# Rework of the PV accumulation, its PSUM layout and its evacuation for all three attention groups, with the related scratch tags moved

A Trainium2 kernel in Tile, reviewed for correctness before it was run.

## The reference

~~~python
import math
import jax
import jax.numpy as jnp
from jax import lax
import numpy as np
D_MODEL = 1024
BATCH = 1
SEQ = 512
DEPTH = 2
CTX_LEN = 256
GRID_W = 64
HEAD_DIM = 64
MIX_W = D_MODEL
A_HEADS = D_MODEL // (4 * HEAD_DIM)
A_DK = HEAD_DIM // 2
A_DV = HEAD_DIM
A_W = A_HEADS * HEAD_DIM
B_HEADS = 3 * D_MODEL // (8 * HEAD_DIM)
B_KV_HEADS = 2
B_W = B_HEADS * HEAD_DIM
B_KV_W = B_KV_HEADS * HEAD_DIM
C_HEADS = 3 * D_MODEL // (8 * HEAD_DIM)
C_W = C_HEADS * HEAD_DIM
WIN_H = 8
WIN_W = 16
Q_BLOCK = 128
ROPE_THETA = 10000.0
EPS = 1e-6
SPLIT_SIZES = (A_W, A_W, A_W, A_W, B_W, B_KV_W, B_KV_W, B_W, C_W, C_W, C_W, C_W)
IN_W = sum(SPLIT_SIZES)
kernel_name = 'hybrid_diff_gqa_natten_prefix_dit'
def rms_norm(x, g):
    xf = x.astype(jnp.float32)
    y = xf * lax.rsqrt(jnp.mean(xf * xf, axis=-1, keepdims=True) + EPS)
    return (y * g.astype(jnp.float32)).astype(x.dtype)
def axial_rope(x, row, col):
    d = x.shape[-1]
    nf = d // 4
    inv = ROPE_THETA ** (-jnp.arange(nf, dtype=jnp.float32) / nf)
    ang = jnp.concatenate([row[:, None] * inv, col[:, None] * inv], axis=-1)
    shape = (1, x.shape[1]) + (1,) * (x.ndim - 3) + (d // 2,)
    cos = jnp.cos(ang).reshape(shape)
    sin = jnp.sin(ang).reshape(shape)
    xf = x.astype(jnp.float32)
    x1, x2 = xf[..., : d // 2], xf[..., d // 2:]
    return jnp.concatenate([x1 * cos - x2 * sin, x2 * cos + x1 * sin], axis=-1).astype(x.dtype)
def map_query_blocks(fn, q):
    b, s = q.shape[:2]
    nb = s // Q_BLOCK
    qb = jnp.moveaxis(q.reshape((b, nb, Q_BLOCK) + q.shape[2:]), 1, 0)
    out = lax.map(fn, qb)
    return jnp.moveaxis(out, 0, 1).reshape((b, s) + out.shape[3:])
def diff_attend(q, k, v, lam):
    s = jnp.einsum('bqhmd,bkhmd->bhmqk', q, k).astype(jnp.float32) * (q.shape[-1] ** -0.5)
    p = jax.nn.softmax(s, axis=-1)
    a = (p[:, :, 0] - lam * p[:, :, 1]).astype(v.dtype)
    return jnp.einsum('bhqk,bkhd->bqhd', a, v)
def gqa_attend(q, k, v):
    b, nq, h, d = q.shape
    kvh = k.shape[2]
    qg = q.reshape(b, nq, kvh, h // kvh, d)
    s = jnp.einsum('bqhgd,bkhd->bhgqk', qg, k).astype(jnp.float32) * (d ** -0.5)
    p = jax.nn.softmax(s, axis=-1).astype(v.dtype)
    o = jnp.einsum('bhgqk,bkhd->bqhgd', p, v)
    return o.reshape(b, nq, h * v.shape[-1])
def neighbourhood_attend(q, k, v, k_ctx, v_ctx, rpb, rows):
    b, s, h, d = q.shape
    kh = min(WIN_H, rows)
    kw = WIN_W
    scale = d ** -0.5
    qg = q.reshape(b, rows, GRID_W, h, d)
    kg = k.reshape(b, rows, GRID_W, h, d)
    vg = v.reshape(b, rows, GRID_W, h, d)
    r = jnp.arange(rows)
    cidx = jnp.arange(GRID_W)
    r0 = jnp.clip(r - kh // 2, 0, rows - kh)
    key_rows = r0[:, None] + jnp.arange(kh)
    k_blk = kg[:, key_rows]
    v_blk = vg[:, key_rows]
    c0 = jnp.clip(cidx - kw // 2, 0, GRID_W - kw)
    in_win = (cidx[None, :] >= c0[:, None]) & (cidx[None, :] < c0[:, None] + kw)
    dr = key_rows - r[:, None] + (WIN_H - 1)
    dc = jnp.clip(cidx[None, :] - cidx[:, None] + (WIN_W - 1), 0, 2 * WIN_W - 2)
    bias = rpb[:, dr[:, None, :, None], dc[None, :, None, :]]
    s_nb = jnp.einsum('brqhd,brkwhd->bhrqkw', qg, k_blk).astype(jnp.float32) * scale
    s_nb = s_nb + bias.astype(jnp.float32)[None]
    s_nb = jnp.where(in_win[:, None, :], s_nb, -jnp.inf)
    s_cx = jnp.einsum('brqhd,bchd->bhrqc', qg, k_ctx).astype(jnp.float32) * scale
    n_nb = kh * GRID_W
    sc = jnp.concatenate([s_nb.reshape(b, h, rows, GRID_W, n_nb), s_cx], axis=-1)
    p = jax.nn.softmax(sc, axis=-1).astype(v.dtype)
    p_nb = p[..., :n_nb].reshape(b, h, rows, GRID_W, kh, GRID_W)
    p_cx = p[..., n_nb:]
    o = jnp.einsum('bhrqkw,brkwhd->brqhd', p_nb, v_blk) + jnp.einsum('bhrqc,bchd->brqhd', p_cx, v_ctx)
    return o.reshape(b, s, h * d)
def split_proj(p):
    idx = np.cumsum(SPLIT_SIZES)[:-1].tolist()
    return jnp.split(p, idx, axis=-1)
def setup_inputs(seed: int = 0) -> dict:
    key = jax.random.key(seed)
    ks = jax.random.split(key, 22)
    nrm = jax.random.normal
    f32 = jnp.float32
    return {
        'x': nrm(ks[0], (BATCH, SEQ, D_MODEL), f32),
        'c': nrm(ks[1], (BATCH, D_MODEL), f32),
        'ctx': nrm(ks[2], (BATCH, CTX_LEN, D_MODEL), f32),
        'c_ctx': nrm(ks[3], (D_MODEL,), f32),
        'norm_g': 1.0 + 0.05 * nrm(ks[4], (DEPTH, D_MODEL), f32),
        'w_ada': nrm(ks[5], (DEPTH, D_MODEL, 3 * D_MODEL), f32) * (0.5 * D_MODEL ** -0.5),
        'b_ada': 0.01 * nrm(ks[6], (DEPTH, 3 * D_MODEL), f32),
        'w_in': nrm(ks[7], (DEPTH, D_MODEL, IN_W), f32) * (D_MODEL ** -0.5),
        'w_out': nrm(ks[8], (DEPTH, MIX_W, D_MODEL), f32) * (MIX_W ** -0.5),
        'diff_q_norm': 1.0 + 0.05 * nrm(ks[9], (DEPTH, A_DK), f32),
        'diff_k_norm': 1.0 + 0.05 * nrm(ks[10], (DEPTH, A_DK), f32),
        'lambda_q1': 0.1 * nrm(ks[11], (DEPTH, A_DK), f32),
        'lambda_k1': 0.1 * nrm(ks[12], (DEPTH, A_DK), f32),
        'lambda_q2': 0.1 * nrm(ks[13], (DEPTH, A_DK), f32),
        'lambda_k2': 0.1 * nrm(ks[14], (DEPTH, A_DK), f32),
        'diff_subln': 1.0 + 0.05 * nrm(ks[15], (DEPTH, A_DV), f32),
        'gqa_q_norm': 1.0 + 0.05 * nrm(ks[16], (DEPTH, HEAD_DIM), f32),
        'gqa_k_norm': 1.0 + 0.05 * nrm(ks[17], (DEPTH, HEAD_DIM), f32),
        'nat_q_norm': 1.0 + 0.05 * nrm(ks[18], (DEPTH, HEAD_DIM), f32),
        'nat_k_norm': 1.0 + 0.05 * nrm(ks[19], (DEPTH, HEAD_DIM), f32),
        'nat_rpb': 0.1 * nrm(ks[20], (DEPTH, C_HEADS, 2 * WIN_H - 1, 2 * WIN_W - 1), f32),
    }
def reference(x, c, ctx, c_ctx, norm_g, w_ada, b_ada, w_in, w_out, diff_q_norm, diff_k_norm,
              lambda_q1, lambda_k1, lambda_q2, lambda_k2, diff_subln, gqa_q_norm, gqa_k_norm,
              nat_q_norm, nat_k_norm, nat_rpb):
    b, s, _ = x.shape
    n_ctx = ctx.shape[1]
    rows = s // GRID_W
    t = jnp.arange(s)
    row = (t // GRID_W).astype(jnp.float32)
    col = (t % GRID_W).astype(jnp.float32)
    for l in range(DEPTH):
        lam_init = 0.8 - 0.6 * math.exp(-0.3 * l)
        sh, sc, gt = jnp.split(jax.nn.silu(c) @ w_ada[l] + b_ada[l], 3, axis=-1)
        sh_c, sc_c, gt_c = jnp.split(jax.nn.silu(c_ctx) @ w_ada[l] + b_ada[l], 3, axis=-1)
        h = rms_norm(x, norm_g[l]) * (1 + sc[:, None]) + sh[:, None]
        hc = rms_norm(ctx, norm_g[l]) * (1 + sc_c) + sh_c
        qa, ka, va, ga, qb, kb, vb, gb, qn, kn, vn, gn = split_proj(h @ w_in[l])
        qa_c, ka_c, va_c, ga_c, qb_c, kb_c, vb_c, gb_c, qn_c, kn_c, vn_c, gn_c = split_proj(hc @ w_in[l])
        lam = (jnp.exp(jnp.sum(lambda_q1[l] * lambda_k1[l])) - jnp.exp(jnp.sum(lambda_q2[l] * lambda_k2[l]))
               + lam_init).astype(jnp.float32)
        qa = axial_rope(rms_norm(qa.reshape(b, s, A_HEADS, 2, A_DK), diff_q_norm[l]), row, col)
        ka = axial_rope(rms_norm(ka.reshape(b, s, A_HEADS, 2, A_DK), diff_k_norm[l]), row, col)
        ka_c = rms_norm(ka_c.reshape(b, n_ctx, A_HEADS, 2, A_DK), diff_k_norm[l])
        va_c = va_c.reshape(b, n_ctx, A_HEADS, A_DV)
        ka_all = jnp.concatenate([ka, ka_c], axis=1)
        va_all = jnp.concatenate([va.reshape(b, s, A_HEADS, A_DV), va_c], axis=1)
        oa = map_query_blocks(lambda q_blk: diff_attend(q_blk, ka_all, va_all, lam), qa)
        ya = (rms_norm(oa, diff_subln[l]) * (1 - lam_init)).reshape(b, s, A_W) * jax.nn.silu(ga)
        qb = axial_rope(rms_norm(qb.reshape(b, s, B_HEADS, HEAD_DIM), gqa_q_norm[l]), row, col)
        kb = axial_rope(rms_norm(kb.reshape(b, s, B_KV_HEADS, HEAD_DIM), gqa_k_norm[l]), row, col)
        kb_c = rms_norm(kb_c.reshape(b, n_ctx, B_KV_HEADS, HEAD_DIM), gqa_k_norm[l])
        vb_c = vb_c.reshape(b, n_ctx, B_KV_HEADS, HEAD_DIM)
        kb_all = jnp.concatenate([kb, kb_c], axis=1)
        vb_all = jnp.concatenate([vb.reshape(b, s, B_KV_HEADS, HEAD_DIM), vb_c], axis=1)
        yb = map_query_blocks(lambda q_blk: gqa_attend(q_blk, kb_all, vb_all), qb) * jax.nn.silu(gb)
        qn = rms_norm(qn.reshape(b, s, C_HEADS, HEAD_DIM), nat_q_norm[l])
        kn = rms_norm(kn.reshape(b, s, C_HEADS, HEAD_DIM), nat_k_norm[l])
        kn_c = rms_norm(kn_c.reshape(b, n_ctx, C_HEADS, HEAD_DIM), nat_k_norm[l])
        vn_c = vn_c.reshape(b, n_ctx, C_HEADS, HEAD_DIM)
        yn = neighbourhood_attend(qn, kn, vn.reshape(b, s, C_HEADS, HEAD_DIM), kn_c, vn_c, nat_rpb[l], rows)
        yn = yn * jax.nn.silu(gn)
        y = jnp.concatenate([ya, yb, yn], axis=-1) @ w_out[l]
        if l < DEPTH - 1:
            qa_c = rms_norm(qa_c.reshape(b, n_ctx, A_HEADS, 2, A_DK), diff_q_norm[l])
            oa_c = diff_attend(qa_c, ka_c, va_c, lam)
            ya_c = (rms_norm(oa_c, diff_subln[l]) * (1 - lam_init)).reshape(b, n_ctx, A_W) * jax.nn.silu(ga_c)
            qb_c = rms_norm(qb_c.reshape(b, n_ctx, B_HEADS, HEAD_DIM), gqa_q_norm[l])
            yb_c = gqa_attend(qb_c, kb_c, vb_c) * jax.nn.silu(gb_c)
            qn_c = rms_norm(qn_c.reshape(b, n_ctx, C_HEADS, HEAD_DIM), nat_q_norm[l])
            yn_c = gqa_attend(qn_c, kn_c, vn_c) * jax.nn.silu(gn_c)
            ctx = ctx + gt_c * (jnp.concatenate([ya_c, yb_c, yn_c], axis=-1) @ w_out[l])
        x = x + gt[:, None] * y
    return x
_drawn_inputs = setup_inputs
def setup_inputs(seed=0):
    import zlib
    import numpy as np
    out = dict(_drawn_inputs(seed))
    spreads = {}
    factors = {'norm_g': 8.0,
     'b_ada': 8.0,
     'diff_q_norm': 8.0,
     'diff_k_norm': 8.0,
     'lambda_q1': 8.0,
     'lambda_k1': 8.0,
     'lambda_q2': 8.0,
     'lambda_k2': 8.0,
     'diff_subln': 8.0,
     'gqa_q_norm': 8.0,
     'gqa_k_norm': 8.0,
     'nat_q_norm': 8.0,
     'nat_k_norm': 8.0,
     'nat_rpb': 8.0}
    for name, (base, spread) in spreads.items():
        noise = np.random.default_rng([zlib.crc32(name.encode()), seed]).standard_normal(out[name].shape)
        drawn = base * np.exp(spread * noise) if base else spread * noise
        out[name] = jnp.asarray(drawn.astype(out[name].dtype))
    for name, factor in factors.items():
        out[name] = (out[name] * factor).astype(out[name].dtype)
    return out
~~~

## The kernel before

This version passed the check below.

Parts that the change does not touch are left out, as marked.

~~~python
import math
from contextlib import ExitStack
import concourse.bass as bass
import concourse.tile as tile
from concourse import mybir
from concourse.masks import make_identity
from concourse._compat import with_exitstack
F32 = mybir.dt.float32
F32R = mybir.dt.float32r
F16 = mybir.dt.float16
U32 = mybir.dt.uint32
I32 = mybir.dt.int32
AF = mybir.ActivationFunctionType
ALU = mybir.AluOpType
AX = mybir.AxisListType
PSUM = bass.MemoryType.PSUM
DRAM = bass.MemoryType.DRAM
EPS = 1e-6
LN_P = 15.0 * math.log(2.0)
QS = 2.0 ** -14
DEPTH = 2
D = 1024
KT = 8
NL = 512
NT = 768
RAWB = 3
HLB = 6
NSM = 512
BT = 6 * 256 + 6 * 192 + 256
REST = {"C": 7}
AK = [[6, 2, 0, 2], [0, 1, 0, 2]]
VSHARE = {"HA": (0, 1), "H": (0, 1), "G": (1, 1), "T": (1, 4), "HC": (1, 8)}
# ... lines 33 to 39 left out
class WStream:
    def __init__(self, nc, pool, pieces, share):
        self.share = share
        self.nc, self.pool, self.pieces = nc, pool, pieces
# ... lines 44 to 46 left out
    def _load(self):
        i = self.nload
        raw = self.pool.tile([128, 768], F32, tag="raw", bufs=RAWB, name="raw")
# ... lines 50 to 55 left out
    def _split(self):
# ... lines 57 to 59 left out
        if kind == "w":
            kts = self.pieces[i][2]
            hi = self.pool.tile([128, 768], F32R, tag="whi", bufs=HLB, name="whi")[:, : kts * n]
            lo = self.pool.tile([128, 768], F32R, tag="wlo", bufs=HLB, name="wlo")[:, : kts * n]
# ... lines 64 to 88 left out
def tile_hybrid_block(ctx: ExitStack, tc: tile.TileContext, xT_d, cT_d, ng_d, w_ada, bT_d, w_in, w_out,
                      small_d, rope_d, btab_d, out):
    nc = tc.nc
    pool = ctx.enter_context(tc.tile_pool(name="sb", bufs=1))
    psS = ctx.enter_context(tc.tile_pool(name="psS", bufs=2, space=PSUM))
    psP = ctx.enter_context(tc.tile_pool(name="psP", bufs=2, space=PSUM))
    psV = ctx.enter_context(tc.tile_pool(name="psV", bufs=2, space=PSUM))
    dram = ctx.enter_context(tc.tile_pool(name="dr", bufs=1, space=DRAM))
    V, A, G, PE, SP = nc.vector, nc.scalar, nc.gpsimd, nc.tensor, nc.sync
    share = Share(nc)
    def sb(shape, dt=F32, tag="", bufs=1):
        return pool.tile(shape, dt, tag=tag, bufs=bufs, name=tag)
# ... lines 101 to 118 left out
    o_d = [dram.tile([NT, D], F32, name=f"o_d{i}") for i in range(DEPTH)]
    g_d = [dram.tile([NT, D], F32, name=f"g_d{i}") for i in range(DEPTH)]
    part_d = dram.tile([128, KT, NT], F32, name="part_d")
    x1_d = dram.tile([128, KT, NL], F32, name="x1_d")
# ... lines 123 to 138 left out
    SW = (NL, NT - NL)
# ... lines 140 to 145 left out
    def new_mods(l):
        mods[l] = (sb([128, KT, 2], F32, "mA", 2), sb([128, KT, 2], F32, "mB", 2), sb([128, KT, 2], F32, "mG", 2))
    def ada_load(l, bs, spare=False):
        ts = []
        for b in bs:
# ... lines 151 to 160 left out
    def ada_pair(load):
# ... lines 162 to 164 left out
        ps = psV.tile([128, 512], F32, tag="pv", name="ada")
        for i in range(2):
            for r in range(2):
                for g in range(4):
                    PE.matmul(ps[32 * g:32 * g + 32, 128 * i:128 * i + 128], lhsT=cS[:, 4 * r + g, :],
                              rhs=ts[2 * i + r][:, g, :], start=(r == 0), stop=(r == 1), tile_position=(0, 32 * g))
        t = sb([128, 256], F32, "tb", 2)
        V.tensor_copy(t, ps[:, 0:256])
        for i in range(2):
            PE.matmul(ps[:, 256 + 2 * i:258 + 2 * i], lhsT=t[:, 128 * i:128 * i + 128], rhs=sel, start=True, stop=True)
        for i, b in enumerate(bs):
            w, kt = divmod(b, 8)
# ... lines 177 to 183 left out
    def ada_blocks(blocks):
# ... lines 185 to 194 left out
        for i, (l, b) in enumerate(blocks):
# ... lines 196 to 198 left out
            ps = (psV if share.phase == "1" else psP).tile([128, 512], F32, tag="pv" if share.phase == "1" else "p",
                                                           name="ada")
            for r in range(2):
                for g in range(4):
                    PE.matmul(ps[32 * g:32 * g + 32, 0:128], lhsT=cS[:, 4 * r + g, :], rhs=ts[r][:, g, :],
                              start=(r == 0), stop=(r == 1), tile_position=(0, 32 * g))
            if i + 1 < len(blocks):
                nxt = prio(-100)(load)(*blocks[i + 1])
            t = sb([128, 128], F32, "adt", 1)
            V.tensor_copy(t, ps[:, 0:128])
            src = ps[:, 128:130]
            PE.matmul(src, lhsT=t, rhs=sel, start=True, stop=True)
            w, kt = divmod(b, 8)
            if w == 1:
# ... lines 213 to 221 left out
    CH = {
        "a0": ([(256, 384)], 384), "a1": ([(640, 128), (0, 256)], 384),
        "b0": ([(1408, 256)], 256), "b1": ([(1024, 384)], 384),
        "c0": ([(2432, 384)], 384), "c1": ([(2816, 384)], 384), "c2": ([(2048, 384)], 384),
        "ga": ([(768, 256)], 256), "gb": ([(1664, 384)], 384), "gn": ([(3200, 384)], 384),
    }
    FA = ["b0", "b1", "gb"]
    FB = ["c0", "c1", "c2", "gn"]
    FC = ["y", "o"]
    YE = 2
    F1 = ["a1", "ga"]
    ORDER = [c for c in ["a0"] + F1 + FA + FB + FC if c in CH]
    VCOL = {"a0": (256, 384), "a1": (0, 128), "b0": (128, 256), "c1": (0, 384)}
# ... lines 235 to 243 left out
    OKT = {"ab": [(0, 3), (3, 2)], "n": [(5, 3)]}
    pieces, pidx = [], {}
    for l in range(DEPTH):
        for c in ORDER:
            cols, n = CH[c]
            pidx[l, c] = []
            for q in range(4):
                srcs, off = [], 0
                for c0, w in cols:
                    srcs.append((w_in[l, 256 * q:256 * q + 256, c0:c0 + w].rearrange("(k p) n -> p k n", p=128),
                                 off, w))
                    off += w
                pidx[l, c].append(len(pieces))
                pieces.append(("w", n, 2, srcs) + ((v_norm(l, c, q),) if c in VCOL else ()))
        for part in ("ab", "n"):
            for oc in range(4):
                pidx[l, part, oc] = []
                for k0, nk in OKT[part]:
                    src = w_out[l, 128 * k0:128 * k0 + 128 * nk, 256 * oc:256 * oc + 256].rearrange(
                        "(k p) n -> p k n", p=128)
                    pidx[l, part, oc].append(len(pieces))
                    pieces.append(("w", 256, nk, [(src, 0, 256)]))
    W = WStream(nc, pool, pieces, share)
    lc = {}
    def pow2(dst, src):
        V.tensor_single_scalar(dst.bitcast(U32), src.bitcast(U32), 0x7F800000, op=ALU.bitwise_and)
    def layer_consts(l):
        sm = sb([128, NSM], F32, "tA", 1)
        SP.dma_start(out=sm, in_=small_d[l:l + 1, :].broadcast_to([128, NSM]))
        rp = sb([128, 384], F32, "xn", 5).rearrange("p (j d) -> p j d", d=96)
        SP.dma_start(out=rp, in_=rope_d)
        dq, dk, gq, gk, nq, nk = (sm[:, a:b] for a, b in
                                  ((0, 32), (32, 64), (64, 128), (128, 192), (192, 256), (256, 320)))
        lq1, lk1, lq2, lk2 = (sm[:, 320 + 32 * i:352 + 32 * i] for i in range(4))
        sub = sm[:, 448:512]
        c = {}
        gn = sb([128, 64], F32, "gnk")
        V.tensor_tensor(out=gn, in0=nq, in1=nk, op=ALU.mult)
        mx = sb([128, 8], F32, "gmx")
        for i, g in enumerate((dq, dk, gq, gk, gn)):
            V.tensor_reduce(out=mx[:, i:i + 1], in_=g, axis=AX.X, op=ALU.max, apply_absolute_value=True)
        pw = sb([128, 8], F32, "gpw")
        pow2(pw[:, 0:5], mx[:, 0:5])
        V.tensor_single_scalar(pw[:, 0:5], pw[:, 0:5], 1.0, op=ALU.max)
        ip = sb([128, 8], F32, "gip")
        V.reciprocal(ip[:, 0:5], pw[:, 0:5])
        sc = sb([128, 8], F32, "gsc", 2)
        V.tensor_scalar(out=sc[:, 0:2], in0=pw[:, 0:4:2], scalar1=2.0 ** -26, scalar2=None, op0=ALU.mult)
        V.tensor_tensor(out=sc[:, 0:2], in0=sc[:, 0:2], in1=pw[:, 1:4:2], op=ALU.mult)
        V.tensor_scalar(out=sc[:, 1:2], in0=sc[:, 1:2], scalar1=2.0, scalar2=None, op0=ALU.mult)
        V.tensor_scalar(out=sc[:, 2:3], in0=pw[:, 4:5], scalar1=2.0 ** -25, scalar2=None, op0=ALU.mult)
        V.tensor_scalar(out=sc[:, 3:6], in0=sc[:, 0:3], scalar1=-1.0, scalar2=None, op0=ALU.mult)
        V.reciprocal(sc[:, 6:7], sc[:, 2:3])
        c["sc"] = {"A": sc[:, 0:1], "B": sc[:, 1:2], "C": sc[:, 2:3]}
        c["nsc"] = {"A": sc[:, 3:4], "B": sc[:, 4:5], "C": sc[:, 5:6]}
# ... lines 299 to 308 left out
        for grp, d, off in (("A", 32, 0), ("B", 64, 32)):
            h = d // 2
            cos, sin = rp[:, :, off:off + h], rp[:, :, off + h:off + d]
            for w in "qk":
                g = c["g"][grp + w]
                t1 = sb([128, 4, d], F32, f"t1{grp}{w}")
                t2 = sb([128, 4, d], F32, f"t2{grp}{w}")
                g1 = g[:, 0:h].unsqueeze(1).to_broadcast([128, 4, h])
                g2 = g[:, h:d].unsqueeze(1).to_broadcast([128, 4, h])
                G.tensor_tensor(out=t1[:, :, 0:h], in0=cos, in1=g1, op=ALU.mult)
                G.tensor_tensor(out=t1[:, :, h:d], in0=cos, in1=g2, op=ALU.mult)
# ... lines 320 to 325 left out
        for i, (a, b) in enumerate(((lq1, lk1), (lq2, lk2))):
            V.tensor_tensor(out=lt, in0=a, in1=b, op=ALU.mult)
            V.tensor_reduce(out=lm[:, i:i + 1], in_=lt, axis=AX.X, op=ALU.add)
        A.activation(out=lm[:, 2:4], in_=lm[:, 0:2], func=AF.Exp)
        V.tensor_tensor(out=lm[:, 4:5], in0=lm[:, 3:4], in1=lm[:, 2:3], op=ALU.subtract)
        V.tensor_scalar(out=lm[:, 4:5], in0=lm[:, 4:5], scalar1=-li, scalar2=None, op0=ALU.add)
        c["nlam"] = lm[:, 4:5]
        V.tensor_reduce(out=lm[:, 5:6], in_=lm[:, 4:5], axis=AX.X, op=ALU.max, apply_absolute_value=True)
        V.tensor_scalar(out=lm[:, 5:6], in0=lm[:, 5:6], scalar1=1.0, scalar2=None, op0=ALU.add)
        pow2(lm[:, 5:6], lm[:, 5:6])
# ... lines 336 to 345 left out
    def norm_finish(st_, pst=None):
        acc = nbuf["t"][:, 0:NT]
        rs = nbuf["t"][:, NT:2 * NT]
        js = range(4) if st_ == 0 else range(4, 6)
        n = len(js)
        c0, w = 128 * js[0], 128 * n
        if pst is None:
            ps = psV.tile([128, 512], F32, tag="pv", name="ssq")
            for i, j in enumerate(js):
                PE.matmul(ps[:, i:i + 1], lhsT=acc[:, 128 * j:128 * j + 128], rhs=colD, start=True, stop=True)
        else:
            ps = pst[:, js[0]:js[0] + n]
        r = rsqrt(ps[:, 0:n], n, 1.0, EPS)
        ps = psV.tile([128, 512], F32, tag="pv", name="rsb")
        for i, j in enumerate(js):
            PE.matmul(ps[:, 128 * i:128 * i + 128], lhsT=r[:, i:i + 1].to_broadcast([128, 128]), rhs=ident,
                      start=True, stop=True)
        A.copy(out=rs[:, c0:c0 + w], in_=ps[:, 0:w])
        return rs[:, c0:c0 + w]
    def norm_both():
        acc = nbuf["t"][:, 0:NT]
        rs = nbuf["t"][:, NT:2 * NT]
        ps = psV.tile([128, 512], F32, tag="pv", name="ssq")
        for j in range(6):
            PE.matmul(ps[:, j:j + 1], lhsT=acc[:, 128 * j:128 * j + 128], rhs=colD, start=True, stop=True)
        r = rsqrt(ps[:, 0:6], 6, 1.0, EPS)
        for st_, js in ((0, range(4)), (1, range(4, 6))):
            ps = psP.tile([128, 512], F32, tag="p", name="rsb")
            for i, j in enumerate(js):
                PE.matmul(ps[:, 128 * i:128 * i + 128], lhsT=r[:, j:j + 1].to_broadcast([128, 128]), rhs=ident,
                          start=True, stop=True)
            A.copy(out=rs[:, 128 * js[0]:128 * js[-1] + 128], in_=ps[:, 0:128 * len(js)])
        return rs[:, 0:NL], rs[:, NL:NT]
    def build_h(l, st_, kt, x, rs):
# ... lines 380 to 389 left out
    NH = {"A": 8, "B": 6, "C": 6}
    NV = {"A": 4, "B": 2, "C": 6}
    def open_group(l, g):
# ... lines 393 to 399 left out
        G.memset(s["V"][:, :, :, 0:1], 1.0)
    def bc(ap, shape):
        return ap.to_broadcast(shape)
    batch = {}
# ... lines 404 to 481 left out
    def v_scale(l, c):
        a = vn[l, c]
        V.tensor_reduce(out=a[:, 4:5], in_=a[:, 0:4], axis=AX.X, op=ALU.add)
        ps = (psV if c == "a0" else psP).tile([128, 512], F32, tag="pv" if c == "a0" else "p", name="vb")
# ... lines 486 to 496 left out
    def h_bound(l):
# ... lines 498 to 503 left out
        ps = (psP if l else psV).tile([128, 512], F32, tag="p" if l else "pv", name="hb")
# ... lines 505 to 531 left out
    GCOL = {"ga": (0, 256), "gb": (256, 384), "gn": (640, 384)}
# ... lines 533 to 543 left out
    def y_turn(pool_, o, f0, n, j, spans):
        k0, nk = f0 // 128, n // 128
        ps = pool_.tile([128, 512], F32, tag="p" if pool_ is psP else "pv", name="yt")
# ... lines 547 to 560 left out
    def y_pair(l, j):
        ps = psP.tile([128, 512], F32, tag="p", name="yt")
# ... lines 563 to 603 left out
    def proj_first(l, c, groups, before):
        open_group(l, c[0].upper())
        n = CH[c][1]
        for gi, js in enumerate(groups):
            accs = []
            for x, j in enumerate(js):
                if x > 1 or gi:
                    if x % 2 == 0:
                        t = psS.tile([128, 1024], F32, tag="s", name="projs")
                    accs.append(t[:, 512 * (x % 2):512 * (x % 2) + n])
                else:
                    accs.append(psP.tile([128, 512], F32, tag="p", name="proj")[:, 0:n])
# ... lines 616 to 627 left out
    def proj(l, chunks):
        for c in chunks:
# ... lines 630 to 632 left out
            for j, n in tl:
                last = j == tl[-1][0]
                ps = psP.tile([128, 512], F32, tag="p", name="proj")
# ... lines 636 to 648 left out
    def units(l, g):
# ... lines 650 to 653 left out
        if l == 0:
            for j in (4, 5):
                if g == "A":
                    cs += [dict(g=g, j=j, lat=False, segs=[2 * h, 2 * h + 1]) for h in range(4)]
                else:
                    cs += [dict(g=g, j=j, lat=False, segs=[3 * i, 3 * i + 2, 3 * i + 1]) for i in range(2)]
        return cs + us if g == "C" else us + cs
    def blocks_of(g, hd):
        if g == "A":
            return hd, 8 + hd, None, None
        if g == "B":
            kv = hd // 3
            b, k1, k2, par = 2 * (hd % 3) + kv, 6 + kv, 8, kv
        else:
            b, k1, k2, par = hd, 6 + hd, 12 + hd // 2, hd % 2
        return b, k1, k2, slice(64 * par, 64 * par + 64)
    def qk_mm(g, ps, hd, q, nq, k, w):
        s = st[g]
        b, k1, k2, r = blocks_of(g, hd)
        (qp, q0), (kp, k0) = q, k
        Q, K = s[qp], s[kp]
        PE.matmul(ps, lhsT=Q[:, b, q0:q0 + nq], rhs=K[:, k1, k0:k0 + w], start=True, stop=r is None)
        if r is not None:
            PE.matmul(ps, lhsT=Q[r, b, q0:q0 + nq], rhs=K[r, k2, k0:k0 + w], start=False, stop=True)
    acc = {}
    @prio(-400)
    def stage_S(l, u, i=0):
        g, j, segs = u["g"], u["j"], u["segs"]
        if g == "C" and u["lat"]:
            if u["segs"][0] % 2 == 0:
                acc["sc"] = psS.tile([128, 1024], F32, tag="s", name="sc")
            ps = acc["sc"][:, 512 * (u["segs"][0] % 2):512 * (u["segs"][0] % 2) + 512]
        else:
            ps = psS.tile([128, 1024], F32, tag="s", name="sc")
        u["ps", i] = ps
        hd = segs[i]
        if not u["lat"]:
            u["w"] = 256
            for i, hd in enumerate(segs):
                qk_mm(g, ps[:, 256 * i:256 * i + 256], hd, ("C", 128 * (j - 4)), 128, ("C", 0), 256)
        elif g != "C":
            u["w"] = 768
            qk_mm(g, ps[:, 0:512], hd, ("L", 128 * j), 128, ("L", 0), 512)
            qk_mm(g, ps[:, 512:768], hd, ("L", 128 * j), 128, ("C", 0), 256)
        elif j < 3:
            u["w"] = 512
            qk_mm(g, ps[:, 0:256], hd, ("L", 128 * j), 128, ("L", 128 * j), 256)
            qk_mm(g, ps[:, 256:512], hd, ("L", 128 * j), 128, ("C", 0), 256)
        else:
            u["w"] = 384
            qk_mm(g, ps[0:64, 0:128], hd, ("L", 384), 64, ("L", 384), 128)
            qk_mm(g, ps[64:128, 0:128], hd, ("L", 448), 64, ("L", 0), 128)
            qk_mm(g, ps[:, 128:384], hd, ("L", 384), 128, ("C", 0), 256)
    def alone(u):
        return u["g"] == "A" and u["lat"]
    def stage_M(l, u, i=0):
        ps, w, ns = u["ps", i], u["w"], 1 if alone(u) else len(u["segs"])
        mx = sb([128, 4], F32, "mx", 8)
        nb = sb([128, 4], F32, "nb", 8)
        if u["g"] == "C" and u["lat"]:
            bt = st["bt"]
            hd = u["segs"][0]
            z = 6 * 256 + 6 * 192
            if u["j"] < 3:
                o0, h = 256 * hd, 256
            else:
                o0, h = 6 * 256 + 192 * hd, 192
            b2 = bass.AP(tensor=bt.tensor, offset=bt.offset + o0, ap=[list(bt.ap[0]), [z - o0, 2], [1, h]])
            v = ps[:, 0:w].rearrange("p (a b) -> p a b", a=2)
            V.tensor_tensor_reduce(out=v, in0=v, in1=b2, scale=1.0, scalar=-3.0e38, op0=ALU.add, op1=ALU.max,
                                   accum_out=mx[:, 0:1])
        else:
            V.tensor_reduce(out=mx[:, 0:ns], in_=ps[:, 0:w * ns].rearrange("p (a b) -> p a b", b=w), axis=AX.X,
                            op=ALU.max)
        V.tensor_scalar(out=nb[:, 0:ns], in0=mx[:, 0:ns], scalar1=lc[l]["nsc"][u["g"]],
                        scalar2=lc[l]["lnp"] if u["g"] == "A" else LN_P, op0=ALU.mult,
                        op1=ALU.add)
        u["nb", i] = nb
    def stage_E(l, u, i=0):
        w = u["w"]
        p = sb([128, 768], F32, "p32", 3)
        if u["g"] == "A" and u["segs"][i] == 0:
            acc["dn", u["j"]] = sb([128, 2, 8], F32, "dn", 3)
        for x in [0] if alone(u) else range(len(u["segs"])):
            hd = u["segs"][i + x]
            kw = dict(accum_out=acc["dn", u["j"]][:, hd % 2, hd // 2:hd // 2 + 1]) if u["g"] == "A" else {}
            A.activation(out=p[:, w * x:w * x + w], in_=u["ps", i][:, w * x:w * x + w], func=AF.Exp,
                         bias=u["nb", i][:, x:x + 1], scale=lc[l]["sc"][u["g"]], **kw)
        u["p", i] = p
    def stage_H(l, u, lo_eng):
        hl = sb([128, 1536], F16, "hl", 4)
        if u["g"] == "A":
            n, h = u["w"], u["segs"][0] // 2
            den = acc["dn", u["j"]]
            p0 = u["p", 0][:, 0:n]
            p = u["p", 1][:, 0:n] if u["lat"] else u["p", 0][:, n:2 * n]
            k = den[:, 1, 4 + h:5 + h]
            V.reciprocal(k, den[:, 1, h:h + 1])
            V.scalar_tensor_tensor(out=k, in0=den[:, 0, h:h + 1], scalar=lc[l]["nlam"], in1=k, op0=ALU.mult,
                                   op1=ALU.mult)
            V.scalar_tensor_tensor(out=p, in0=p, scalar=k, in1=p0, op0=ALU.mult, op1=ALU.add)
        else:
            n = u["w"] * len(u["segs"])
            p = u["p", 0][:, 0:n]
        A.copy(out=hl[:, 0:n], in_=p)
        lo_eng.tensor_tensor(out=hl[:, n:2 * n], in0=p, in1=hl[:, 0:n], op=ALU.subtract)
        pt = sb([128, 12, 128], F16, "pt", 4)
        SP.dma_start_transpose(out=pt[:, 0:n // 64, :], in_=hl[:, 0:2 * n])
        u["pt"] = pt
    def stage_PV(l, u):
        g, j, segs, w = u["g"], u["j"], u["segs"], u["w"]
        s = st[g]
        pt = u["pt"]
        if g == "A":
            segs = segs[:1]
        nb = w * len(segs) // 128
        for i, hd in enumerate(segs):
            if g == "A":
                sl, vh, width = hd // 2, hd // 2, 4
            else:
                sl, vh, width = hd % 3, (hd // 3 if g == "B" else hd), 3
            if sl == 0:
                acc["pv"] = psV.tile([128, 512], F32, tag="pv", name="pv")
            c0, nc0 = (1, 128) if g == "A" else (0, 129)
            po = acc["pv"][:, (nc0 + 1) // 2 * 2 * sl:][:, 0:nc0]
            V_ = s["V"][:, :, vh, :]
            if not u["lat"]:
                blocks = [(2 * i, 4, None), (2 * i + 1, 5, None)]
            elif g != "C":
                blocks = [(b, b, None) for b in range(6)]
            elif j < 3:
                blocks = [(2, 4, None), (3, 5, None), (0, j, None), (1, j + 1, None)]
            else:
                blocks = [(1, 4, None), (2, 5, None), (0, 3, 0), (0, 0, 64)]
            first = True
            for x, (b, vt, half) in enumerate(blocks):
                last = x == len(blocks) - 1
                r = slice(0, 128) if half is None else slice(half, half + 64)
                stop = last or half == 0
                PE.matmul(po[r, :], lhsT=pt[:, b, r], rhs=V_[:, vt, c0:129], start=first, stop=False)
                PE.matmul(po[r, 0:65 - c0], lhsT=pt[:, nb + b, r], rhs=V_[:, vt, c0:65], start=False, stop=stop)
                first = False
            if (sl == width - 1) if len(segs) == 1 else (i == len(segs) - 1):
                pv_evac(l, u, g, j, hd // width if g != "A" else 0, width, acc["pv"])
    def pv_evac(l, u, g, j, idx, width, ps):
        s = st[g]
        if g == "A":
            tA = sb([128, 512], F32, "tA", 1)
            tv, sq = (tA[:, a:a + 256].rearrange("p (h d) -> p h d", d=64) for a in (0, 256))
            V.tensor_reduce(out=tv, in_=bass.AP(tensor=ps.tensor, offset=ps.offset,
                                                ap=[list(ps.ap[0]), [128, 4], [1, 64], [64, 2]]),
                            axis=AX.X, op=ALU.add)
            o = sb([128, 384], F32, "o", 2)
            ov = o[:, 0:256].rearrange("p (h d) -> p h d", d=64)
            r = acc["dn", j][:, 0, 4:8]
            V.reciprocal(r, acc["dn", j][:, 0, 0:4])
            V.tensor_tensor(out=r, in0=r, in1=s["cA"], op=ALU.mult)
            V.tensor_tensor(out=ov, in0=tv, in1=bc(r.unsqueeze(2), [128, 4, 64]), op=ALU.mult)
            G.tensor_tensor(out=sq, in0=ov, in1=ov, op=ALU.mult)
            ss = sb([128, 4], F32, "ssA", 4)
            V.tensor_reduce(out=ss, in_=sq, axis=AX.X, op=ALU.add)
            ss = rsqrt(ss, 4, 1.0 / 64, EPS, "rsA", 2)
            V.tensor_tensor(out=ov, in0=ov, in1=bc(ss.unsqueeze(2), [128, 4, 64]), op=ALU.mult)
            G.tensor_tensor(out=ov, in0=ov, in1=bc(lc[l]["sub"].unsqueeze(1), [128, 4, 64]), op=ALU.mult)
            share("G").tensor_tensor(out=o[:, 0:256], in0=o[:, 0:256], in1=acc["g", j], op=ALU.mult)
            SP.dma_start(out=o_d[l][128 * j:128 * j + 128, 0:256], in_=o[:, 0:256])
            return
        v = ps[:, 0:130 * width].rearrange("p (h c) -> p h c", c=130)
        den = v[:, :, 0:1]
        two = bass.AP(tensor=ps.tensor, offset=ps.offset + 1,
                      ap=[list(ps.ap[0]), [130, width], [1, 64], [64, 2]])
        if idx == 0:
            acc["o"] = sb([128, 384], F32, "o", 2)
        o = acc["o"]
        ov = o[:, 192 * idx:192 * idx + 192].rearrange("p (h d) -> p h d", d=64)
        V.tensor_reduce(out=ov, in_=two, axis=AX.X, op=ALU.add)
        r = sb([128, 4], F32, "rB", 6)
        V.reciprocal(r[:, 0:3], den.rearrange("p h c -> p (h c)"))
        V.tensor_scalar(out=r[:, 0:3], in0=r[:, 0:3], scalar1=s["si2"], scalar2=None, op0=ALU.mult)
        V.tensor_tensor(out=ov, in0=ov, in1=bc(r[:, 0:3].unsqueeze(2), [128, 3, 64]), op=ALU.mult)
        if idx == 1:
            share("G").tensor_tensor(out=o, in0=o, in1=acc["g", j], op=ALU.mult)
            if g == "B" and st.get("y") != l:
                SP.dma_start(out=o_d[l][128 * j:128 * j + 128, 256:640], in_=o)
                return
            if g == "B":
                y_turn(psV, o, 256, 384, j, [(0, 128, 128 * (j % 4))])
                turned.add((l, g, j))
                return
            if j > 3:
                spans = [(0, 128, 128 * (j - 4))]
            elif j < 3:
                spans = [(0, 128, 128 * j + 64)]
            else:
                spans = [(0, 64, 448), (64, 64, 0)]
            y_turn(psV, o, 640, 384, j, spans)
            turned.add((l, g, j))
    turned = set()
    def gate_load(l, g, j):
        f0, n = GCOL["ga" if g == "A" else "gb" if g == "B" else "gn"]
        t = sb([128, 384], F32, "gt", 2)[:, 0:n]
        if g == "C" and j == 3:
            SP.dma_start(out=t[0:64], in_=g_d[l][448:512, 640:1024])
            SP.dma_start(out=t[64:128], in_=g_d[l][0:64, 640:1024])
        else:
            r0 = 128 * j + (64 if g == "C" and j < 3 else 0)
            SP.dma_start(out=t, in_=g_d[l][r0:r0 + 128, f0:f0 + n])
        acc["g", j] = t
    def attn(l, g):
        us = units(l, g)
        n = len(us)
        if g == "A":
            cA = sb([128, 4], F32, "cA", 1)
# ... lines 867 to 875 left out
        LAG, HLAG = 4, 1
        late = []
        for x in range(n + LAG):
            if x >= LAG:
                k = x - LAG + 1
                if k == n or us[k]["j"] != us[x - LAG]["j"]:
                    while late and late[0] == us[x - LAG]["j"] and any(t not in gates for t in gate_tiles(l, g, late[0])):
                        st["pump"]()
            if x < n:
                if us[x]["segs"][0] == 0:
                    late.append(us[x]["j"])
                pair = g == "C" and us[x]["lat"]
                if alone(us[x]):
                    for i in range(2):
# ... lines 890 to 895 left out
                elif x % 2 == 0:
                    for f_ in (stage_S, stage_M, stage_E):
                        f_(l, us[x])
                        f_(l, us[x + 1])
            while late and all(t in gates for t in gate_tiles(l, g, late[0])):
                gate_load(l, g, late.pop(0))
            if HLAG <= x < n + HLAG:
                stage_H(l, us[x - HLAG], share("H"))
            if x >= LAG:
                stage_PV(l, us[x - LAG])
# ... lines 906 to 909 left out
    def n_quanta(l, chunks):
        return sum(4 * len(tiles_of(l, c)) if c in CH else (6 if l == 0 else 4) * 2 if c == "y" else
                   8 if c == "n" else 8 * (4 if l == 0 else 2) for c in chunks)
    def fill(l, toks):
# ... lines 914 to 934 left out
    def both(l, g, chunks, lead=0):
        share.phase = g
        f = fill(l, chunks)
        nf = n_quanta(l, chunks)
        na = len(units(l, g)) + 4
        for _ in range(lead):
            next(f, None)
# ... lines 942 to 946 left out
        for x, _ in enumerate(attn(l, g)):
            want = min(nf, lead + (nf - lead - REST.get(g, 0)) * (x + 1) // (na - (YE if g == "B" else 0)))
            while done[0] < want:
                next(f, None)
                done[0] += 1
            if g == "B" and done[0] >= nf and st.get("y") != l:
                run(f)
                open_y(l)
                st["y"] = l
        run(f)
    def out_mm(ps, l, part, oc, b, st_, done):
        w = SW[st_]
        kts = [(i, k0 + k, k) for i, (k0, nk) in zip(pidx[l, part, oc], OKT[part]) for k in range(nk)]
        for x, (i, kt, k) in enumerate(kts):
            hi, lo = W.hl[i]
            yh, yl = yT["h"][st_][:, kt, :], yT["l"][st_][:, kt, :]
            wh, wl = (t[:, k, 128 * b:128 * b + 128] for t in (hi, lo))
            PE.matmul(ps[:, 0:w], lhsT=wh, rhs=yh, start=(x == 0), stop=False)
            PE.matmul(ps[:, 0:w], lhsT=wh, rhs=yl, start=False, stop=False)
            PE.matmul(ps[:, 0:w], lhsT=wl, rhs=yh, start=False, stop=(x == len(kts) - 1))
            if done and (x == len(kts) - 1 or kts[x + 1][0] != i):
                W.done(i)
    def out_parts(l):
# ... lines 970 to 974 left out
        for oc in range(4):
            if oc == 1 and l + 1 < DEPTH:
                layer_consts(l + 1)
                h_bound(l + 1)
            for st_ in range(2 if l == 0 else 1):
                _, t0, w = streams[st_]
                for b in range(2):
# ... lines 982 to 984 left out
                    else:
                        xo = sb([128, 576], F32, "stg", 2) if st_ == 0 else sb([128, 384], F32, "tb", 2)
                        xo = xo[:, 0:w]
                        SP.dma_start(out=xo, in_=xT_d[:, db, t0:t0 + w])
                    ps = psP.tile([128, 512], F32, tag="p", name="op")
                    out_mm(ps, l, "ab", oc, b, st_, b == 1 and (st_ == 1 or l))
                    V.scalar_tensor_tensor(out=xo, in0=ps[:, 0:w], scalar=mods[l][2][:, db, st_:st_ + 1], in1=xo,
                                           op0=ALU.mult, op1=ALU.add)
# ... lines 993 to 996 left out
    def out_final(l, db, st_, dst_t):
        _, t0, w = streams[st_]
        xo = sb([128, 768], F32, *(("hl", 4) if db % 2 else ("pt", 4)))[:, 0:w]
        SP.dma_start(out=xo, in_=part_d[:, db, t0:t0 + w])
        ps = psP.tile([128, 512], F32, tag="p", name="op")
        out_mm(ps, l, "n", db // 2, db % 2, st_, db % 2 == 1 and st_ == 0)
        dst = dst_t[:, db, :]
        V.scalar_tensor_tensor(out=dst, in0=ps[:, 0:w], scalar=mods[l][2][:, db, st_:st_ + 1], in1=xo,
                               op0=ALU.mult, op1=ALU.add)
        if st_ == 0:
            SP.dma_start(out=x1_d[:, db, :], in_=dst)
        norm_acc(dst, db, st_)
    def out_n(ps, l, db, cols, done):
        kts = [(i, k0 + k, k) for i, (k0, nk) in zip(pidx[l, "n", db // 2], OKT["n"]) for k in range(nk)]
        for x, (i, kt, k) in enumerate(kts):
            yh, yl = (cols(yT[a][0][:, kt, :]) for a in "hl")
            wh, wl = (t[:, k, 128 * (db % 2):128 * (db % 2) + 128] for t in W.hl[i])
            PE.matmul(ps, lhsT=wh, rhs=yh, start=(x == 0), stop=False)
            PE.matmul(ps, lhsT=wh, rhs=yl, start=False, stop=False)
            PE.matmul(ps, lhsT=wl, rhs=yh, start=False, stop=(x == len(kts) - 1))
        if done:
            W.done(i)
    def out_head(l, db):
        ps = psP.tile([128, 512], F32, tag="p", name="oh")[:, 0:384]
        out_n(ps, l, db, lambda t: t[:, 64:448], False)
        dst = st["part", db // 4][:, db % 4, 64:448]
        V.scalar_tensor_tensor(out=dst, in0=ps, scalar=mods[l][2][:, db, 0:1], in1=dst, op0=ALU.mult, op1=ALU.add)
        SP.dma_start(out=out[:, db, 128:512], in_=dst)
    def out_tail(l):
        for h in range(2):
            ps = psP.tile([128, 512], F32, tag="p", name="ot")
            p = st["part", h]
            t = sb([128, 4, 128], F32, "tA", 1)
            v = [ps[:, 128 * d:128 * d + 128].rearrange("p (a t) -> p a t", a=2) for d in range(4)]
            for d in range(4):
                out_n(v[d], l, 4 * h + d, ends, d % 2 == 1)
            for d in range(4):
                V.scalar_tensor_tensor(out=t[:, d, :].rearrange("p (a t) -> p a t", a=2), in0=v[d], scalar=mods[l][2][:, 4 * h + d, 0:1],
                                       in1=ends(p[:, d, :]), op0=ALU.mult, op1=ALU.add)
            SP.dma_start(out=out[:, 4 * h:4 * h + 4, 0:128], in_=t)
    def ends(t):
        return bass.AP(tensor=t.tensor, offset=t.offset, ap=[list(x) for x in t.ap[:-1]] + [[448, 2], [1, 64]])
    def norm_acc(src, db, st_, spare=False):
        _, t0, w = streams[st_]
        acc = nbuf["t"][:, t0:t0 + w]
        if db == 0:
            A.activation(out=acc, in_=src, func=AF.Square)
            return
        if spare and st_:
            sq = sb([128, 384], F32, "xn", 5)[:, 0:w]
        else:
            sq = sb([128, 768], F32, "p32", 3)[:, 0:w]
        A.activation(out=sq, in_=src, func=AF.Square)
        V.tensor_tensor(out=acc, in0=acc, in1=sq, op=ALU.add)
    make_identity(nc, ident)
    G.memset(ones, 1.0)
    G.memset(colD, 1.0 / D)
    G.memset(cS, 0.0)
    if True:
# ... lines 1056 to 1061 left out
        warm = psS.tile([128, 1024], F32, tag="s", name="warm")
        for h, n in ((1, 2), (2, 1), (3, 1)):
            for _ in range(n):
                PE.matmul(warm[:, 0:512], lhsT=ident, rhs=x[0][:, 2 * h, :], start=True, stop=True)
        SP.dma_start(out=ng, in_=ng_d)
        SP.dma_start(out=bT, in_=bT_d)
# ... lines 1068 to 1076 left out
        for kt in range(KT):
            for st_ in range(2):
                norm_acc(x[st_][:, kt, :], kt, st_, True)
        ada0 = [ada_load(0, (8, 0))]
        W.advance(1)
        for kt in range(1, KT):
            ada0.append(ada_load(0, (8 + kt, kt), kt % 3 == 2))
            if kt % 2 == 1 and kt < 7:
                W.advance(kt // 2 + 2)
        ada_pair(ada0[0])
# ... lines 1087 to 1096 left out
        st["ada"] = ada_blocks([(0, b) for b in range(16, 24)] + [(1, b) for kt in range(KT) for b in (8 + kt, kt)]
                               + [(1, b) for b in range(16, 24)])
        share.phase = "1"
        proj_first(0, "a0", [[0, 1, 2, 3, 4, 5]], before0)
        for _ in range(AK[0][0] + 1):
            ada_step()
        for l in range(DEPTH):
            share.phase = "1"
            st["cad"] = AK[l][1]
            run(fill(l, F1))
# ... lines 1107 to 1135 left out
_INS = ["xT", "cT", "ng", "w_ada", "bT", "w_in", "w_out", "small", "rope", "btab"]
# ... lines 1137 to 1183 left out
def kernel(**inputs):
# ... lines 1185 to 1192 left out
    for name in _INS:
        a = _np.ascontiguousarray(data[name])
        arrays[f"in_{name}_dram"] = a
        args.append(nc.dram_tensor(f"in_{name}_dram", a.shape, _mybir.dt.from_np(a.dtype), kind="ExternalInput").ap())
    args.append(nc.dram_tensor("out_0_dram", (128, KT, NL), F32, kind="ExternalOutput").ap())
# ... lines 1198 to 1205 left out
~~~

## The change

The low half of V is now accumulated into the same PSUM columns as the high half, so evacuation no longer needs a pairwise `tensor_reduce`. Each head then takes 64 or 66 columns, and all six heads of a B or C query tile fit in one bank and are evacuated once. The reciprocal of the denominator is folded into the gate on GpSimd, so one VectorE multiply takes the result out of PSUM. The `tA` scratch buffer is replaced by the `sq` and `stg` tags in the places shown.

~~~diff
--- before.py
+++ after.py
@@ -267,9 +267,9 @@
     lc = {}
     def pow2(dst, src):
         V.tensor_single_scalar(dst.bitcast(U32), src.bitcast(U32), 0x7F800000, op=ALU.bitwise_and)
     def layer_consts(l):
-        sm = sb([128, NSM], F32, "tA", 1)
+        sm = sb([128, 576], F32, "stg", 2)[:, 0:NSM]
         SP.dma_start(out=sm, in_=small_d[l:l + 1, :].broadcast_to([128, NSM]))
         rp = sb([128, 384], F32, "xn", 5).rearrange("p (j d) -> p j d", d=96)
         SP.dma_start(out=rp, in_=rope_d)
         dq, dk, gq, gk, nq, nk = (sm[:, a:b] for a, b in
@@ -767,16 +767,14 @@
         if g == "A":
             segs = segs[:1]
         nb = w * len(segs) // 128
         for i, hd in enumerate(segs):
-            if g == "A":
-                sl, vh, width = hd // 2, hd // 2, 4
-            else:
-                sl, vh, width = hd % 3, (hd // 3 if g == "B" else hd), 3
+            sl, vh = (hd // 2, hd // 2) if g == "A" else (hd, hd // 3 if g == "B" else hd)
             if sl == 0:
                 acc["pv"] = psV.tile([128, 512], F32, tag="pv", name="pv")
-            c0, nc0 = (1, 128) if g == "A" else (0, 129)
-            po = acc["pv"][:, (nc0 + 1) // 2 * 2 * sl:][:, 0:nc0]
+            c0, step = (1, 64) if g == "A" else (0, 66)
+            po = acc["pv"][:, step * sl:step * sl + 65 - c0]
+            pv = po[:, 1 - c0:65 - c0]
             V_ = s["V"][:, :, vh, :]
             if not u["lat"]:
                 blocks = [(2 * i, 4, None), (2 * i + 1, 5, None)]
             elif g != "C":
@@ -789,21 +787,19 @@
             for x, (b, vt, half) in enumerate(blocks):
                 last = x == len(blocks) - 1
                 r = slice(0, 128) if half is None else slice(half, half + 64)
                 stop = last or half == 0
-                PE.matmul(po[r, :], lhsT=pt[:, b, r], rhs=V_[:, vt, c0:129], start=first, stop=False)
-                PE.matmul(po[r, 0:65 - c0], lhsT=pt[:, nb + b, r], rhs=V_[:, vt, c0:65], start=False, stop=stop)
+                PE.matmul(po[r, :], lhsT=pt[:, b, r], rhs=V_[:, vt, c0:65], start=first, stop=False)
+                PE.matmul(pv[r, :], lhsT=pt[:, b, r], rhs=V_[:, vt, 65:129], start=False, stop=False)
+                PE.matmul(po[r, :], lhsT=pt[:, nb + b, r], rhs=V_[:, vt, c0:65], start=False, stop=stop)
                 first = False
-            if (sl == width - 1) if len(segs) == 1 else (i == len(segs) - 1):
-                pv_evac(l, u, g, j, hd // width if g != "A" else 0, width, acc["pv"])
-    def pv_evac(l, u, g, j, idx, width, ps):
+            if sl == (3 if g == "A" else 5) or (len(segs) == 3 and segs[0] == 3 and i == 2):
+                pv_evac(l, u, g, j, acc["pv"])
+    def pv_evac(l, u, g, j, ps):
         s = st[g]
         if g == "A":
-            tA = sb([128, 512], F32, "tA", 1)
-            tv, sq = (tA[:, a:a + 256].rearrange("p (h d) -> p h d", d=64) for a in (0, 256))
-            V.tensor_reduce(out=tv, in_=bass.AP(tensor=ps.tensor, offset=ps.offset,
-                                                ap=[list(ps.ap[0]), [128, 4], [1, 64], [64, 2]]),
-                            axis=AX.X, op=ALU.add)
+            tv = ps[:, 0:256].rearrange("p (h d) -> p h d", d=64)
+            sq = sb([128, 384], F32, "sq", 2)[:, 0:256].rearrange("p (h d) -> p h d", d=64)
             o = sb([128, 384], F32, "o", 2)
             ov = o[:, 0:256].rearrange("p (h d) -> p h d", d=64)
             r = acc["dn", j][:, 0, 4:8]
             V.reciprocal(r, acc["dn", j][:, 0, 0:4])
@@ -817,23 +813,17 @@
             G.tensor_tensor(out=ov, in0=ov, in1=bc(lc[l]["sub"].unsqueeze(1), [128, 4, 64]), op=ALU.mult)
             share("G").tensor_tensor(out=o[:, 0:256], in0=o[:, 0:256], in1=acc["g", j], op=ALU.mult)
             SP.dma_start(out=o_d[l][128 * j:128 * j + 128, 0:256], in_=o[:, 0:256])
             return
-        v = ps[:, 0:130 * width].rearrange("p (h c) -> p h c", c=130)
-        den = v[:, :, 0:1]
-        two = bass.AP(tensor=ps.tensor, offset=ps.offset + 1,
-                      ap=[list(ps.ap[0]), [130, width], [1, 64], [64, 2]])
-        if idx == 0:
-            acc["o"] = sb([128, 384], F32, "o", 2)
-        o = acc["o"]
-        ov = o[:, 192 * idx:192 * idx + 192].rearrange("p (h d) -> p h d", d=64)
-        V.tensor_reduce(out=ov, in_=two, axis=AX.X, op=ALU.add)
-        r = sb([128, 4], F32, "rB", 6)
-        V.reciprocal(r[:, 0:3], den.rearrange("p h c -> p (h c)"))
-        V.tensor_scalar(out=r[:, 0:3], in0=r[:, 0:3], scalar1=s["si2"], scalar2=None, op0=ALU.mult)
-        V.tensor_tensor(out=ov, in0=ov, in1=bc(r[:, 0:3].unsqueeze(2), [128, 3, 64]), op=ALU.mult)
-        if idx == 1:
-            share("G").tensor_tensor(out=o, in0=o, in1=acc["g", j], op=ALU.mult)
+        v = ps[:, 0:396].rearrange("p (h c) -> p h c", c=66)
+        o = sb([128, 384], F32, "o", 2)
+        r = sb([128, 8], F32, "rB", 4)[:, 0:6]
+        V.reciprocal(r, v[:, :, 0:1].rearrange("p h c -> p (h c)"))
+        V.tensor_scalar(out=r, in0=r, scalar1=s["si2"], scalar2=None, op0=ALU.mult)
+        gt = acc["g", j].rearrange("p (h d) -> p h d", d=64)
+        G.tensor_tensor(out=gt, in0=gt, in1=bc(r.unsqueeze(2), [128, 6, 64]), op=ALU.mult)
+        V.tensor_tensor(out=o.rearrange("p (h d) -> p h d", d=64), in0=v[:, :, 1:65], in1=gt, op=ALU.mult)
+        if True:
             if g == "B" and st.get("y") != l:
                 SP.dma_start(out=o_d[l][128 * j:128 * j + 128, 256:640], in_=o)
                 return
             if g == "B":
@@ -1025,9 +1015,9 @@
     def out_tail(l):
         for h in range(2):
             ps = psP.tile([128, 512], F32, tag="p", name="ot")
             p = st["part", h]
-            t = sb([128, 4, 128], F32, "tA", 1)
+            t = sb([128, 576], F32, "stg", 2)[:, 0:512].rearrange("p (d t) -> p d t", t=128)
             v = [ps[:, 128 * d:128 * d + 128].rearrange("p (a t) -> p a t", a=2) for d in range(4)]
             for d in range(4):
                 out_n(v[d], l, 4 * h + d, ends, d % 2 == 1)
             for d in range(4):
~~~

## The check

The check is the build for the chip, then a run in the instruction-level simulator with its race detector on. The run must end, and the outputs must be finite and agree with the reference within bounds. The ways it can end:

A. it passes
B. a data race: two accesses to the same memory (SBUF, PSUM or DRAM) that nothing orders, a PSUM bank conflict among them
C. a semaphore race: a wait that different increments can meet, or an increment or clear that is not ordered with a wait and can change what the wait sees
D. deadlock or hang: instructions wait on each other for ever, whether the build finds the cycle, the simulator stops, or the run times out
E. NaN or inf turns up in an output or on the way
F. wrong values: finite, but they differ from the reference by more than the check allows
G. a read of memory that was never written or still holds another tile's data, or an access out of bounds
H. the build refuses the kernel: no space, an operand or instruction that the hardware rules do not allow, or a check of the builder such as low-precision accumulation
I. the chip stops the program with an error

## The review, before the run

**When evacuation fires (least trusted).** The bank is now opened at `if sl == 0` with `sl = hd` for B and C. It is closed by `if sl == (3 if g == "A" else 5) or (len(segs) == 3 and segs[0] == 3 and i == 2)`.

Latent units appear to carry one head each in the order 0 to 5, because the old close at `sl == width - 1` needed head 2 last in its triple. For those the test fires once, after head 5.

Context units (layer 0, j = 4 and 5) are built as `segs=[3 * i, 3 * i + 2, 3 * i + 1]`, which gives [0, 2, 1] and then [3, 5, 4]. Tracing the second unit:
- i=0, hd=3: neither clause holds.
- i=1, hd=5: `sl == 5` holds, so `pv_evac` runs. Head 4 has no matmul yet.
- i=2, hd=4: the matmuls are issued, the second clause holds, and `pv_evac` runs again.

The old code used `i == len(segs) - 1` for these units and fired once. The new second clause knows that head 4 comes last, but the first clause is not limited to single-head units.

**What the early call reads.** `V.reciprocal(r, v[:, :, 0:1]...)` reads columns 0, 66, 132, 198, 264 and 330. The final multiply reads `v[:, :, 1:65]`, including columns 265–328. Columns 264–328 belong to head 4 and have not been written in this tile.

In group B the context units follow the latent ones (`us + cs`). The two `psV` slots have by then held four latent tiles that wrote those same columns. The j=4 context tile takes one of those slots, so these bytes still belong to an earlier tile. Head 4's matmuls come later in the code and must wait for this read (write after read on the same tile), so the scheduler cannot repair the order.

**Second consequence.** `gt` is `acc["g", j]` rewritten in place, so the second call multiplies the gate by `r` again. Even if the stale read were let through, every context head would carry an extra reciprocal factor. That would reach `ctx` and layer 1.

**PSUM accumulation.** `start=first` clears written-bits over the bank and the touched quadrants, as the Trainium skill's PSUM page says. Earlier heads are complete by then and keep their data. Within a head, the first matmul covers all of `po`. The `pv` matmul covers columns 1–64 for B/C and 0–63 for A, which lie inside it, so it accumulates. For C at j=3 the two 64-row halves sit in different quadrants, and each half stops on its own last matmul. Safe.

**Bank capacity.** B/C use 6 × 66 = 396 columns and A uses 4 × 64 = 256, both within 512. Safe.

**Group A.** Context `segs` are cut to one head and `sl` runs 0 to 3, so evacuation fires once. `tv` is the only PSUM input of its multiply, and GpSimd touches only tiles in SBUF. Safe.

**B/C operands.** GpSimd touches the gate and `r`, both in SBUF. VectorE takes one PSUM input. `r` has six of eight columns, all written before use. Safe apart from the early call.

**Numerics.** Adding hi·hi, hi·lo and lo·hi in one fp32 accumulator matches the old reduce up to rounding. The denominator column gets only the p-hi and p-lo terms, as before.

**Scratch tags.** `sm` previously shared the single-slot `tA`. `stg` at [128, 576] holds both 512-column uses. `sq` with two buffers costs 3072 bytes per partition if the tag is new, against up to 2048 freed with `tA`. Hidden uses of these tags leave a small space or slot risk.

**Races and semaphores.** All accesses go through Tile tiles, and no manual wait is added.

Chances: A 2%, B 2%, C 1%, D 3%, E 8%, F 9%, G 71%, H 3%, I 1%.

Forecast: G.

## The result

The version read memory that it had not written, or went out of bounds.

~~~text
RuntimeError: Attempt to read data for psum tensor pv_5579 (id: 176) accessed memory that's potentially conflicting with
  - pv_4680 (line 773, id: 148)
~~~

## The repair

A later version passed the same check. Against the failing version:

~~~diff
--- before.py
+++ after.py
@@ -786,19 +786,19 @@
             first = True
             for x, (b, vt, half) in enumerate(blocks):
                 last = x == len(blocks) - 1
                 r = slice(0, 128) if half is None else slice(half, half + 64)
                 stop = last or half == 0
                 PE.matmul(po[r, :], lhsT=pt[:, b, r], rhs=V_[:, vt, c0:65], start=first, stop=False)
                 PE.matmul(pv[r, :], lhsT=pt[:, b, r], rhs=V_[:, vt, 65:129], start=False, stop=False)
                 PE.matmul(po[r, :], lhsT=pt[:, nb + b, r], rhs=V_[:, vt, c0:65], start=False, stop=stop)
                 first = False
-            if sl == (3 if g == "A" else 5) or (len(segs) == 3 and segs[0] == 3 and i == 2):
+            if (segs[0] == 3 and i == 2) if len(segs) == 3 else sl == (3 if g == "A" else 5):
                 pv_evac(l, u, g, j, acc["pv"])
     def pv_evac(l, u, g, j, ps):
         s = st[g]
         if g == "A":
             tv = ps[:, 0:256].rearrange("p (h d) -> p h d", d=64)
             sq = sb([128, 384], F32, "sq", 2)[:, 0:256].rearrange("p (h d) -> p h d", d=64)
             o = sb([128, 384], F32, "o", 2)
             ov = o[:, 0:256].rearrange("p (h d) -> p h d", d=64)
             r = acc["dn", j][:, 0, 4:8]
@@ -816,34 +816,33 @@
             return
         v = ps[:, 0:396].rearrange("p (h c) -> p h c", c=66)
         o = sb([128, 384], F32, "o", 2)
         r = sb([128, 8], F32, "rB", 4)[:, 0:6]
         V.reciprocal(r, v[:, :, 0:1].rearrange("p h c -> p (h c)"))
         V.tensor_scalar(out=r, in0=r, scalar1=s["si2"], scalar2=None, op0=ALU.mult)
         gt = acc["g", j].rearrange("p (h d) -> p h d", d=64)
         G.tensor_tensor(out=gt, in0=gt, in1=bc(r.unsqueeze(2), [128, 6, 64]), op=ALU.mult)
         V.tensor_tensor(out=o.rearrange("p (h d) -> p h d", d=64), in0=v[:, :, 1:65], in1=gt, op=ALU.mult)
-        if True:
-            if g == "B" and st.get("y") != l:
-                SP.dma_start(out=o_d[l][128 * j:128 * j + 128, 256:640], in_=o)
-                return
-            if g == "B":
-                y_turn(psV, o, 256, 384, j, [(0, 128, 128 * (j % 4))])
-                turned.add((l, g, j))
-                return
-            if j > 3:
-                spans = [(0, 128, 128 * (j - 4))]
-            elif j < 3:
-                spans = [(0, 128, 128 * j + 64)]
-            else:
-                spans = [(0, 64, 448), (64, 64, 0)]
-            y_turn(psV, o, 640, 384, j, spans)
+        if g == "B" and st.get("y") != l:
+            SP.dma_start(out=o_d[l][128 * j:128 * j + 128, 256:640], in_=o)
+            return
+        if g == "B":
+            y_turn(psV, o, 256, 384, j, [(0, 128, 128 * (j % 4))])
             turned.add((l, g, j))
+            return
+        if j > 3:
+            spans = [(0, 128, 128 * (j - 4))]
+        elif j < 3:
+            spans = [(0, 128, 128 * j + 64)]
+        else:
+            spans = [(0, 64, 448), (64, 64, 0)]
+        y_turn(psV, o, 640, 384, j, spans)
+        turned.add((l, g, j))
     turned = set()
     def gate_load(l, g, j):
         f0, n = GCOL["ga" if g == "A" else "gb" if g == "B" else "gn"]
         t = sb([128, 384], F32, "gt", 2)[:, 0:n]
         if g == "C" and j == 3:
             SP.dma_start(out=t[0:64], in_=g_d[l][448:512, 640:1024])
             SP.dma_start(out=t[64:128], in_=g_d[l][0:64, 640:1024])
         else:
             r0 = 128 * j + (64 if g == "C" and j < 3 else 0)
~~~

## Which parts matter

Each of these was run through the same check:

- only the part of the repair at lines 795 to 795 (from `if sl == (3 if g == "A" else 5) or (len(segs) == 3 and segs[0] == 3 an`) of the failing version: passed the check
- only the part of the repair at lines 825 to 841 (from `if True:`) of the failing version: read memory that it had not written, or went out of bounds, as before

## Why

**The fault.** The cause is the condition that decides when a finished bank is evacuated:

`if sl == (3 if g == "A" else 5) or (len(segs) == 3 and segs[0] == 3 and i == 2):`

After the change `sl` is the head number for groups B and C, so the first clause means "head 5 has just been accumulated". That marks the end of a tile only where head 5 comes last.

The B and C context units of layer 0 are built as `segs=[3 * i, 3 * i + 2, 3 * i + 1]`, which gives [0, 2, 1] and [3, 5, 4]. Going through the second list:

- i=0, head 3: both clauses are false.
- i=1, head 5: `sl == 5` is true, so `pv_evac` is called. Head 4 has no matmul yet.
- i=2, head 4: its matmuls are issued, the second clause is true, and `pv_evac` is called again on the same tile.

**How the message comes about.** `pv_evac` for B and C views the bank as `ps[:, 0:396]` with 66 columns per head. Head 4 owns columns 264 to 329. In the early call, `V.reciprocal(r, v[:, :, 0:1]...)` reads columns 0, 66, 132, 198, 264 and 330. The final multiply reads `v[:, :, 1:65]`, which includes columns 265 to 328.

At that point nothing has written head 4's columns in this tile. The tag has two slots, so its bank has served earlier tiles, and those bytes still count as an earlier tile's.

That fits the message: a read of `pv_5579` conflicts with `pv_4680 (line 773, id: 148)`. By the hunk header, line 773 is `acc["pv"] = psV.tile(...)`, so both are PV accumulators. Head 4's matmuls come later in code order and have to wait for this read, so reordering could not have supplied the data.

**A second effect.** `gt` is `acc["g", j]`, and `G.tensor_tensor(out=gt, in0=gt, ...)` rewrites it in place. Two calls scale the gate twice. This never came to a value comparison, because the run stopped at the read.

**The repair.** The new condition is `(segs[0] == 3 and i == 2) if len(segs) == 3 else sl == (3 if g == "A" else 5)`. Three-head units now use the first head of the list and the position in it, and single-head units use only `sl`:

- For [0, 2, 1] it never fires.
- For [3, 5, 4] it fires once, after head 4.
- Group A cuts `segs` to one head before the loop, so it still fires at `sl == 3`.

This is a cure. The early read is gone and the gate is scaled once. The run with only line 795 changed passed the whole check, values included.

The removal of `if True:` only re-indents the tail of `pv_evac`. Applied alone, it failed as before, so it has no part in the fault or the cure. The scratch tags, the 64- and 66-column layout and the three-matmul accumulation are unchanged in the passing version.

**What is not settled.** The message names no instruction and no group. The reciprocal is the first such read in code order, and columns 264 and up lie outside what a group A tile writes. Whether the failing tile belonged to B or C, and which earlier trip `pv_4680` came from, cannot be counted out from the parts printed.

## On a chip

It would do harm: the Trainium skill's PSUM page says that unwritten bytes of a bank keep their old data, so the early call would take head 4's denominator from an earlier tile without an error. By the code, the second call would then multiply an already scaled gate by `r` again, giving wrong context rows in layer 0 that feed layer 1. This rests on that page and the code, and was not run.

## The review in hindsight

The review was right in both cause and letter. The deciding step was to run the new condition over the context list head by head: "i=1, hd=5: `sl == 5` holds, so `pv_evac` runs. Head 4 has no matmul yet." It then turned this into columns 264–328 of the bank and saw that program order places the read before the head 4 matmuls.

It also kept the secondary effect, the gate scaled twice, apart from the first failure, which is why it chose G over F. Its hedged assumption that latent units carry single heads in rising order agrees with the passing run, which relies on `sl == 5` for them. Its remaining doubt about scratch space is closed by the same run.

One detail is argued from the code and not confirmed by the message. It places the stale read in group B, after "four latent tiles", and the message does not name the group. The forecast did not depend on it.

## What to carry to other kernels

When a change replaces "last position in the list" by "last index value" as the sign that an accumulator is complete, run the new test over every order in which the indices are produced, including permuted lists such as [3, 5, 4]. Two clauses joined by `or` can both hold within one unit, so count how often the consumer fires per tile as well as whether it fires. When several small results are merged into one bank with one evacuation, check that every column the evacuation reads has been written in that same tile earlier in code order. If the consumer modifies an operand in place, a second call can be a fault of its own.
